# A change to a kernel

A Trainium2 kernel in raw Bass. Each change is traced through the code before it is run; then its result is given, and at the end why.

## The inputs

From the reference program:

~~~python
D_MODEL = 1024
BATCH = 1
SEQ = 1024
DEPTH = 2
DEC_BATCH = 8
DEC_SEQ = 1
PAST_LEN = 256
PAGE_SIZE = 128
MLSTM_HEADS = 4
MLSTM_DV = D_MODEL // 2 // MLSTM_HEADS
MLSTM_DK = MLSTM_DV // 2
MLSTM_CHUNK = 128
FOX_HEADS = 8
FOX_DH = D_MODEL // 2 // FOX_HEADS
Q_BLOCK = 128
RWKV_DH = 64
RWKV_HEADS = D_MODEL // RWKV_DH
RWKV_DECAY_RANK = 64
RWKV_A_RANK = 64
RWKV_G_RANK = 128
FFN_HIDDEN = -(-8 * D_MODEL // (3 * 256)) * 256
EPS = 1e-6
GN_EPS = 64e-5
IN_SIZES = (MLSTM_HEADS * MLSTM_DK, MLSTM_HEADS * MLSTM_DK, MLSTM_HEADS * MLSTM_DV, MLSTM_HEADS * MLSTM_DV,
            MLSTM_HEADS, MLSTM_HEADS, FOX_HEADS * FOX_DH, FOX_HEADS * FOX_DH, FOX_HEADS * FOX_DH, FOX_HEADS)
IN_COLS = sum(IN_SIZES)
MIX_WIDTH = MLSTM_HEADS * MLSTM_DV + FOX_HEADS * FOX_DH
kernel_name = 'mlstm_fox_rwkv7_hybrid_step'
~~~

The reference program's inputs, by name, type and shape:

~~~text
x_prompt: float32 [1, 1024, 1024]
x_sample: float32 [8, 1, 1024]
cache_fox_k: float32 [1, 20, 128, 8, 64]
cache_fox_v: float32 [1, 20, 128, 8, 64]
cache_fox_lf: float32 [1, 20, 128, 8]
state_mlstm_c: float32 [1, 8, 4, 64, 128]
state_mlstm_n: float32 [1, 8, 4, 64]
state_mlstm_m: float32 [1, 8, 4]
state_rwkv_s: float32 [1, 8, 16, 64, 64]
state_rwkv_shift: float32 [1, 8, 1024]
page_table: int32 [8, 2]
norm_g: float32 [2, 4, 1024]
hyb_w_in: float32 [1, 1024, 3088]
mlstm_i_bias: float32 [1, 4]
mlstm_f_bias: float32 [1, 4]
mlstm_out_g: float32 [1, 512]
fox_f_bias: float32 [1, 8]
hyb_w_out: float32 [1, 1024, 1024]
rwkv_mix: float32 [1, 6, 1024]
rwkv_w_r: float32 [1, 1024, 1024]
rwkv_w_k: float32 [1, 1024, 1024]
rwkv_w_v: float32 [1, 1024, 1024]
rwkv_w_o: float32 [1, 1024, 1024]
rwkv_w0: float32 [1, 1024]
rwkv_w1: float32 [1, 1024, 64]
rwkv_w2: float32 [1, 64, 1024]
rwkv_a0: float32 [1, 1024]
rwkv_a1: float32 [1, 1024, 64]
rwkv_a2: float32 [1, 64, 1024]
rwkv_g1: float32 [1, 1024, 128]
rwkv_g2: float32 [1, 128, 1024]
rwkv_k_k: float32 [1, 1024]
rwkv_k_a: float32 [1, 1024]
rwkv_r_k: float32 [1, 16, 64]
rwkv_ln_w: float32 [1, 1024]
rwkv_ln_b: float32 [1, 1024]
ffn_w_gate: float32 [2, 1024, 2816]
ffn_w_up: float32 [2, 1024, 2816]
ffn_w_down: float32 [2, 2816, 1024]
~~~

## The kernel

This version passes the check below. Parts that the changes do not touch are left out, as marked.

~~~python
import math
from contextlib import ExitStack
import numpy as np
import concourse.bass as bass
from concourse import mybir
F32 = mybir.dt.float32
F32R = mybir.dt.float32r
I32 = mybir.dt.int32
ALU = mybir.AluOpType
ACT = mybir.ActivationFunctionType
AX = mybir.AxisListType
P = 128
D = 1024
TP = 1024
NS = 8
T = TP + NS
KT = D // P
# ... lines 18 to 28 left out
FH, DH = 8, 64
RH = 16
NPAGES, PAGE = 2, 128
BIG = 1.0e30
START = 1
LN2 = math.log(2.0)
class Steps:
    def __init__(self, sem, names):
        self.sem, self.names = sem, list(names)
    def __getitem__(self, name):
        return self.names.index(name) + 1
    def of(self, name, n):
        return n * len(self.names) + self[name]
    def chain(self, eng, ins, name, n=None):
        ins.then_inc(self.sem, 1)
        eng.wait_ge(self.sem, (self[name] if n is None else self.of(name, n)) + START)
class Order:
    def __init__(self, sem, names, ahead, first, end, items):
        self.sem, self.value, self.done = sem, {}, 0
# ... lines 48 to 57 left out
def decoder_step(nc, io):
    with ExitStack() as ctx:
# ... lines 60 to 65 left out
        def sb(name, shape, dt=F32):
            return nc.alloc_sbuf_tensor_at(name, shape, dt, offset=take(4 * int(np.prod(shape[1:]))))
        sems = []
        def sem(name):
            sems.append(ctx.enter_context(nc.semaphore(name)))
            return sems[-1]
# ... lines 72 to 74 left out
        def dram(name, shape):
            return nc.dram_tensor(name, shape, F32, kind="Internal").ap()
        ident = sb("ident", [P, P])
        ones = sb("ones", [P, P])
        base_xT = take(KT * T * 4)
        xT = nc.alloc_sbuf_tensor_at("xT", [P, KT, T], F32, offset=base_xT)
# ... lines 81 to 87 left out
        EPS_C, ONE_C, SHIFT_C, GN_C = (cst[:, i:i + 1] for i in range(4))
        SIZE = {"hl": 2 * KT * T * 4, "o": KT * T * 4, "h": KT * T * 4, "s": 5 * T * 4}
        base = {r: take(n) for r, n in SIZE.items()}
        small = [take(544), 544]
        def at(region, name, shape, offset, dt=F32):
# ... lines 93 to 109 left out
        ROW = T * 4
# ... lines 111 to 115 left out
        sq = at("s", "sq", [P, 2, T], 0)
# ... lines 117 to 122 left out
        PS = ctx.enter_context(nc.psum_tensor("PS", [P, 8, 512], F32))
# ... lines 124 to 185 left out
        def load_x_sync(sp):
# ... lines 187 to 191 left out
            for name, shape in (("norm_g", "l i (k p) -> (l i k) p"), ("rwkv_mix", "o i (k p) -> (o i k) p"),
# ... lines 193 to 195 left out
                src = io[name].rearrange(shape or "o (k p) -> (o k) p", **({"h": 2} if "h d" in shape else {"p": P}))
# ... lines 197 to 230 left out
        def x_copy(eng_copy, half, t):
            src = PS[:, 2 * (t % 2) + half, :].rearrange("p (k n) -> p k n", k=4)
# ... lines 233 to 353 left out
        def load_w(sp, u, k, src, dst=None):
# ... lines 355 to 384 left out
        def load_pairs(sp, name, pairs, w, c0=0, k_off=0):
# ... lines 386 to 389 left out
        def store_scalar(act, name, pairs, dst, row0, s0, func=ACT.Copy, k_off=0):
# ... lines 391 to 528 left out
        def gates_gpsimd(pool):
# ... lines 530 to 538 left out
            pool.affine_select(out=mask_st[:, :], in_=mask_st[:, :], compare_op=ALU.is_ge, fill=BIG,
                               base=0, pattern=[[1, P]], channel_multiplier=-1).then_inc(gp, 1)
            pool.affine_select(out=mask_ts[:, :], in_=mask_ts[:, :], compare_op=ALU.is_ge, fill=-BIG,
                               base=0, pattern=[[-1, P]], channel_multiplier=1).then_inc(gp, 1)
# ... lines 543 to 640 left out
        BH = NS * MH
# ... lines 642 to 649 left out
        def packer(region, start=0):
            off = [start]
            def put(name, shape, dt=F32):
                a = off[0]
                off[0] += (4 * int(np.prod(shape[1:])) + 31) // 32 * 32
                places[name] = (region, a, off[0])
                return at(region, name, shape, a, dt)
            return put
        put = packer("h", 9216)
# ... lines 659 to 664 left out
        put = packer("o", 28992)
        d_h, d_hn, d_sq = put("d_h", [BH, DV]), put("d_hn", [BH, DV]), put("d_sq", [BH, DV])
        put = packer("o", 31040)
# ... lines 668 to 673 left out
        put = packer("h", 1024)
# ... lines 675 to 737 left out
        def sample_gpsimd(pool):
# ... lines 739 to 741 left out
            EP.chain(pool, pool.affine_select(out=d_tri[:, :], in_=ones[:, :], compare_op=ALU.is_ge, fill=0.0,
                                              base=-1, pattern=[[-1, P]], channel_multiplier=1), "tri")
            for name, base, m in (("s1", 0, 1), ("s2", R4 - 1, -1)):
                EP.chain(pool, pool.affine_select(out=d_spread[:, :], in_=d_spread[:, :], compare_op=ALU.is_ge, fill=0.0,
                                                  base=base, pattern=[[m, P]], channel_multiplier=-m * R4), name)
            for name, base, m in (("g1", 0, 1), ("g2", R4 - 1, -1)):
                EP.chain(pool, pool.affine_select(out=d_gather[:, :], in_=d_gather[:, :], compare_op=ALU.is_ge, fill=0.0,
                                                  base=base, pattern=[[-m * R4, BH]], channel_multiplier=m), name)
# ... lines 750 to 786 left out
        def sample_vector(dve, x):
            c = lambda ins, name: EV.chain(dve, ins, name)
            tt, ts, stt = nc.vector.tensor_tensor, nc.vector.tensor_scalar, nc.vector.scalar_tensor_tensor
# ... lines 790 to 812 left out
                c(nc.vector.tensor_reduce(d_par[:, DV:DV + 1], d_t4[:, :], AX.X, ALU.add), "ns")
# ... lines 814 to 824 left out
                dve.wait_ge(EA.sem, EA["rs"] + START)
# ... lines 826 to 831 left out
        def hybrid_sync(sp):
            def weights(t):
# ... lines 834 to 1002 left out
        def hybrid_vector(dve):
            tt, stt = nc.vector.tensor_tensor, nc.vector.scalar_tensor_tensor
# ... lines 1005 to 1209 left out
        def fox_tensor(pe):
# ... lines 1211 to 1213 left out
            def turn_kv(p, n, h):
                ring_free(pe, f"{n}{p}.{h}")
                src = (fx_in_v if n == "v" else fx_in_k)[p % 2]
# ... lines 1217 to 1332 left out
        def fox_scalar(act):
            def keep_kv(p, n, h):
                name = f"{n}{p}.{h}"
                dst = (fx_vt if n == "v" else fx_kt)[p % 2]
# ... lines 1337 to 1402 left out
        def fox_vector(dve):
# ... lines 1404 to 1420 left out
            def sample(j):
                c = lambda ins, name: FV.chain(dve, ins, name)
                tt, ts, stt = nc.vector.tensor_tensor, nc.vector.tensor_scalar, nc.vector.scalar_tensor_tensor
# ... lines 1424 to 1501 left out
        rw = dram("rw", [6 * D, T])
        RW = {n: i * D for i, n in enumerate("rkvsag")}
        mix2 = dram("mix2", [D, T])
# ... lines 1505 to 1511 left out
        NZ = 4
# ... lines 1513 to 1515 left out
        z_out = [sem(f"z_out{i}") for i in range(NZ)]
        xkeep = dram("xkeep", [P, KT * T])
        MIXES = (("w", 1), ("a", 4), ("g", 5), ("r", 0), ("k", 2), ("v", 3))
        LORA = (("w", "wa", slice(0, 64), ACT.Tanh, "s"), ("a", "wa", slice(64, 128), ACT.Copy, "a"),
# ... lines 1520 to 1610 left out
        def mixes_tensor(pe):
            def tile(n, u, k, full, also=lambda kt: None):
                pe.wait_ge(w_split[u], k + 1 + START)
                pe.wait_ge(psum_free[u], k + START)
                for kt in range(KT):
                    pe.wait_ge(act_ready, KT * (R0 + n) + kt + 1 + START)
                    for part, (w, x) in enumerate(((w_hi, act_hi), (w_hi, act_lo), (w_lo, act_hi))):
                        for c in range(NCH):
                            mm = nc.tensor.matmul(PS[:, 3 * u + c, 0:CH], w[:, u, kt, :], x[:, kt, CH * c:CH * c + CH],
                                                  start=(kt == 0 and part == 0), stop=(kt == KT - 1 and part == 2))
                    mm.then_inc(full if kt == KT - 1 else act_used, 1)
                    also(kt)
            def second(n, j):
                rows = LORA[n][2]
# ... lines 1625 to 1664 left out
        def mixes_scalar(act):
# ... lines 1666 to 1671 left out
            def first(n):
                m, pair, rows, func, _ = LORA[n]
# ... lines 1674 to 1684 left out
            def rounded(n):
                rows = LORA[n][2]
# ... lines 1687 to 1692 left out
            def keep(n, j):
# ... lines 1694 to 1700 left out
                dst = chunks(z_st[q % NZ][:, :])
# ... lines 1702 to 1753 left out
        def mixes_vector(dve):
            h0, a0 = KT * made(R0), KT * R0
            for g in range(KT * len(MIXES) + 1):
# ... lines 1757 to 1764 left out
                if g >= 1:
# ... lines 1766 to 1771 left out
                    if 1 <= n <= 3 and k == 1:
                        rows = LORA[n - 1][2]
                        dve.wait_ge(lora_hi_ready, n + START)
                        nc.vector.tensor_tensor(lora_lo[rows, :], lora[rows, :], lora_hi[rows, :].bitcast(F32), ALU.subtract).then_inc(lora_ready, 1)
        C0 = math.exp(-0.5)
        NG = 2
        GP = RH // 2 // NG
        GH = 2 * GP
        ITEMS = NT * NG
# ... lines 1781 to 1783 left out
        arenas = {"xT": [base_xT, base_xT + KT * ROW], "regions": [base["hl"], base["s"] + 3 * ROW], "weights": [slots["w_hi"], slots["w_lo"] + 2 * KT * P * 4]}
        def room(name, shape, arena="regions"):
            offset, end = arenas[arena]
            arenas[arena][0] += (4 * int(np.prod(shape[1:])) + 31) // 32 * 32
            assert arenas[arena][0] <= end, (name, arenas[arena][0] - end)
            return nc.alloc_sbuf_tensor_at(name, shape, F32, offset=offset)
# ... lines 1790 to 1799 left out
        t_V, t_B, t_K = (room(f"t_{n}", [P, slots_, W4]) for n, slots_ in (("V", 3), ("B", 2), ("K", 2)))
        g_N, g_AK, g_RB, g_RK = (room(f"g_{n}", [P, 2, GH, P]) for n in ("N", "AK", "RB", "RK"))
        i_nc, i_C = room("i_nc", [P, GH, 32]), room("i_C", [P, 5, GH, 32])
        i_X, i_T = room("i_X", [P, 2, 2, GH, 32]), room("i_T", [P, GH, 32])
        i_XT, i_Xa, i_T64 = room("i_XT", [P, GH, P]), room("i_Xa", [P, GH, DH]), room("i_T64", [P, GH, DH])
        q_rhs, q_u = room("q_rhs", [P, 2, GP, DH]), room("q_u", [P, 2, GP, DH])
        q_S = room("q_S", [P, NG, 2, GP, DH])
        q_y, q_sq, q_rs = (room(f"q_{n}", [P, GP, P], "weights") for n in ("y", "sq", "rs"))
        q_o = room("q_o", [P, 2, GP, P], "weights")
        m_reset = room("m_reset", [P, GP, P], "xT")
        m_strict, m_incl, m_bd64, m_cen, m_bd32 = (room(f"m_{n}", [P, P], "xT") for n in ("strict", "incl", "bd64", "cen", "bd32"))
# ... lines 1811 to 1824 stand in the diff
        BA = Order(sem("sc_act"), "t:s sq:s pe0:s iP:s D:n t4:i ln:s rs:s ysq:o t8:i yln:o yrs:o t16:i tV:s nc:s n:s t32:i tB:s w21:i x21:i t64:i y:n f:s tK:s t2:s rkc:s", AHEAD, -2, ITEMS + 1, ITEMS)
        BV = Order(sem("sc_dve"), "cs:s mid:s cc:s dm:n xs2:i x2:i rhs:n ss:s xs4:i x4:i u:n kkn:s A:s xs8:i x8:i yn:o st:n S:n B:s xs16:i x16:i K:s ct:s xi:s xt:s ak:s bv:s rb:s tr:i", AHEAD, -2, ITEMS + 1, ITEMS)
        BP = Order(sem("sc_pe"), "pAS:n pT4:i pkk:s pcen:o pX4:i pU:n pT8:i pvar:o pX8:i pBU:n ptV:s pT16:i pX16:i pN:s pT32:i pY:n pX32:i pAK:s ptB:s pT64:i pbon:s pRB:s pX64:i ptK:s pT2:s pRK:s pX2:s", AHEAD, -2, ITEMS + 1, ITEMS)
# ... lines 1828 to 1834 stand in the diff
        quad = lambda i: slice(32 * i, 32 * i + 32)
        item = lambda n: (n // NG, n % NG)
# ... lines 1837 to 1839 left out
        def per_pair(name, g):
            return vecs[:, VEC[name] + GP * g:VEC[name] + GP * g + GP].rearrange("p (q o) -> p q o", o=1).broadcast_to([P, GP, P])
        def per_col(name):
# ... lines 1843 to 1848 stand in the diff
            for i in range(NZ):
                sp.wait_ge(z_out[i], 16 * 24 // NZ + START)
            for u in range(2):
                sp.wait_ge(stored[u], 16 * (S0 + 8) + START)
            for k in range(-4, ITEMS + 1):
                n, o = k + 4, k - 1
                if n < ITEMS:
                    c, g = item(n)
                    part = lambda name: tile(rw[RW[name] + W4 * g:RW[name] + W4 * g + W4, P * c:P * c + P])
# ... lines 1858 to 1864 left out
                            sp.wait_ge(stored[u], 16 * (S0 + 8 + GP // 2 * (g + 1)) + START)
                    for name in "vg":
# ... lines 1867 to 1878 stand in the diff
                    sp.dma_start(tile(mix2[W4 * g:W4 * g + W4, P * c:P * c + P]), q_o[:, o % 2, :, :]).then_inc(out_st[o % 2], 16)
            for g in range(NG):
                sp.wait_ge(SC["s_copied"], g + 1 + START)
                sp.dma_start(io["p_rwkv_s"][0, 0, GH * g:GH * g + GH].rearrange("h v k -> v h k"),
                             s_kept[g].rearrange("v (h k) -> v h k", k=DH)).then_inc(SC["s_out"], 16)
# ... lines 1884 to 1890 stand in the diff
            for m in (2, 4, 8, 16, 32, 64):
                view = d_bd[m][:, :].rearrange("p (q i) -> p q i", i=m)
                GM.chain(pool, pool.affine_select(out=view, in_=ones[:, :].rearrange("p (q i) -> p q i", i=m), compare_op=ALU.is_ge, fill=0.0,
                                                  base=0, pattern=[[-m, P // m], [0, m]], channel_multiplier=1), f"bd{m}a")
                GM.chain(pool, pool.affine_select(out=view, in_=view, compare_op=ALU.is_ge, fill=0.0,
                                                  base=m - 1, pattern=[[m, P // m], [0, m]], channel_multiplier=-1), f"bd{m}b")
            GM.chain(pool, pool.affine_select(out=m_strict[:, :], in_=ones[:, :], compare_op=ALU.is_ge, fill=0.0,
                                              base=-1, pattern=[[1, P]], channel_multiplier=-1), "strict")
        def levels_gpsimd(pool):
# ... lines 1900 to 1903 left out
            GM.chain(pool, pool.affine_select(out=m_incl[:, :], in_=ones[:, :], compare_op=ALU.is_ge, fill=0.0,
                                              base=0, pattern=[[1, P]], channel_multiplier=-1), "incl")
# ... lines 1906 to 1908 left out
        def masks_vector(dve):
            tt, ts = nc.vector.tensor_tensor, nc.vector.tensor_scalar
# ... lines 1911 to 1916 left out
        def scan_gpsimd(pool):
# ... lines 1918 to 1920 left out
            pool.sem_inc(SC["region"], 1)
            GM.chain(pool, pool.memset(q_S[:, :, 0, :, :], 0.0), "S")
            for k in range(-2, ITEMS + 1):
                s, i, o = k + 2, k + 1, k - 1
                if s < ITEMS:
# ... lines 1926 to 1929 left out
                        pool.wait_ge(BV.sem, BV.of("kkn", s - 1))
# ... lines 1931 to 1938 left out
                    tt(f_kp[:, :, :], f_in["k"][:, x, :, :], f_t[:, :, :], ALU.mult).then_inc(BG.sem, BG.turn("kp", s))
                    pool.wait_ge(BG.sem, BG.of("kp", s))
                    tt(f_rk[:, :, :], f_rk[:, :, :], f_kp[:, :, :], ALU.mult).then_inc(BG.sem, BG.turn("rk", s))
# ... lines 1942 to 1945 left out
                    tt(f_R[:, s % 3, :, :], f_in["r"][:, x, :, :], f_Pe[:, :, 1:P + 1], ALU.mult).then_inc(BG.sem, BG.turn("R", s))
                    pool.wait_ge(BV.sem, BV.of("kkn", s))
                    if s:
# ... lines 1949 to 1955 stand in the diff
                    pool.wait_ge(BV.sem, BV.of("yn", o))
                    if o >= 2:
# ... lines 1958 to 1960 left out
                    tt(q_o[:, o % 2, :, :], q_o[:, o % 2, :, :], f_e[:, o % 4, :, :], ALU.add).then_inc(BG.sem, BG.turn("o", o))
                if 0 <= i < ITEMS:
# ... lines 1963 to 1965 left out
                    spread = lambda w, blocks: i_X[:, i % 2, w, :, :].rearrange("p h (r t) -> p h r t", r=1).broadcast_to([P, GH, blocks, 32])
# ... lines 1967 to 1969 left out
                if s < ITEMS:
                    g, x = s % NG, s % 2
                    bv = f_e[:, s % 4, :, :]
                    pool.wait_ge(BV.sem, BV.of("bv", s))
                    pool.wait_ge(in_b[s % 2], 32 * (s // 2 + 1) + START)
                    tt(bv, bv, per_pair("rwkv_ln_b", g), ALU.add).then_inc(BG.sem, BG.turn("ea", s))
# ... lines 1976 to 1979 left out
        def scan_tensor(pe):
# ... lines 1981 to 2006 left out
            for k in range(-2, ITEMS + 1):
# ... lines 2008 to 2010 left out
                S = q_S[:, n % NG, (n // NG) % 2, :, :]
# ... lines 2012 to 2016 left out
                        pe.wait_ge(BV.sem, BV.of("S", n - 1))
# ... lines 2018 to 2030 left out
                    pe.wait_ge(BA.sem, BA.of("sq", s))
# ... lines 2032 to 2034 left out
                        pe.wait_ge(ZV.sem, ZV["ss"] + START)
                    if k == 3:
                        pe.wait_ge(ZV.sem, ZV["bv"] + START)
# ... lines 2038 to 2046 left out
                    pe.wait_ge(BV.sem, BV.of("tr", n))
# ... lines 2048 to 2063 left out
                        pe.wait_ge(BV.sem, BV.of("ss", s))
# ... lines 2065 to 2081 left out
                        pe.wait_ge(BV.sem, BV.of("ss", s))
# ... lines 2083 to 2141 left out
                    pe.wait_ge(BG.sem, BG.of("rk", s))
                    pe.wait_ge(BA.sem, BA.of("tB", s))
                    sums(m_bd64, f_rk, 4).then_inc(BP.sem, BP.turn("pbon", s))
                    pe.wait_ge(BG.sem, BG.of("R", s))
# ... lines 2146 to 2154 left out
                    pe.wait_ge(BV.sem, BV.of("bv", s))
# ... lines 2156 to 2162 left out
                        pe.wait_ge(BV.sem, BV.of("tr", i))
# ... lines 2164 to 2167 left out
                        pe.wait_ge(ZA.sem, ZA["sq"] + START)
                        mm(PS[:, 4, 0:8 * NS], m_bd64[:, :], z_ns[:, :, :].rearrange("p k t -> p (k t)"), start=True, stop=True).then_inc(ZT.sem, 1)
                    else:
                        pe.wait_ge(ZV.sem, ZV["rk"] + START)
                        mm(PS[:, 4, 0:8 * NS], m_bd64[:, :], z_rk[:, :, :].rearrange("p k t -> p (k t)"), start=True, stop=True).then_inc(ZT.sem, 1)
            pe.wait_ge(BV.sem, BV.of("S", ITEMS - 1))
# ... lines 2174 to 2177 left out
        def scan_scalar(act):
            AC = nc.scalar.activation
            nc.scalar.preload_act_table_set("natural_log_exp_and_others")
            act.wait_ge(SC["region"], 1 + START)
            for k in range(-2, ITEMS + 1):
# ... lines 2183 to 2189 left out
                if live_s:
# ... lines 2191 to 2193 left out
                        act.wait_ge(BG.sem, BG.of("kp", s - 1))
# ... lines 2195 to 2198 left out
                    if s:
                        act.wait_ge(BV.sem, BV.of("kkn", s - 1))
                    AC(f_ns[:, :, :], f_kk[:, :, :], ACT.Square).then_inc(BA.sem, BA.turn("sq", s))
                    act.wait_ge(BV.sem, BV.of("cc", s))
                    if s:
                        act.wait_ge(BV.sem, BV.of("A", s - 1))
                        act.wait_ge(BG.sem, BG.of("R", s - 1))
                        act.wait_ge(BV.sem, BV.of("K", s - 1))
                    AC(f_Pe[:, :, 1:P + 1], f_cs[:, :, :], ACT.Exp, scale=-C0)
                    AC(f_Pe[:, :, 0:1], c_mid[:, s % 4, :].rearrange("p (q o) -> p q o", o=1), ACT.Exp, scale=C0).then_inc(BA.sem, BA.turn("pe0", s))
                    AC(f_iP[:, :, :], f_cs[:, :, :], ACT.Exp, scale=C0).then_inc(BA.sem, BA.turn("iP", s))
# ... lines 2210 to 2215 stand in the diff
                if k == 1:
                    act.wait_ge(ZV.sem, ZV["ss"] + START)
                    AC(z_ns[:, :, :], z_ns[:, :, :], ACT.Ln, scale=2.0 ** 20).then_inc(ZA.sem, 1)
                    act.wait_ge(ZA.sem, ZA["ln"] + START)
                    AC(z_ns[:, :, :], z_ns[:, :, :], ACT.Exp, scale=-0.5, bias=SHIFT_C).then_inc(ZA.sem, 1)
                if live_i:
                    keep_T(4)
                if live_s:
                    act.wait_ge(BV.sem, BV.of("ss", s))
                    AC(f_ns[:, :, :], f_ns[:, :, :], ACT.Ln, scale=2.0 ** 20).then_inc(BA.sem, BA.turn("ln", s))
                    act.wait_ge(BA.sem, BA.of("ln", s))
                    AC(f_ns[:, :, :], f_ns[:, :, :], ACT.Exp, scale=-0.5, bias=SHIFT_C).then_inc(BA.sem, BA.turn("rs", s))
# ... lines 2228 to 2269 left out
                if live_s:
# ... lines 2271 to 2273 left out
                    for q in range(GP):
                        ins = AC(f_f[:, s % 4, q, :], f_in["g"][:, x, q, :], ACT.Identity, scale=vec("rwkv_ln_w", GP * g + q))
# ... lines 2276 to 2278 left out
                    keep_T(2)
                    act.wait_ge(BP.sem, BP.of("pRK", s))
                    nc.scalar.copy(g_RK[:, x, :, :], two_banks(0)).then_inc(BA.sem, BA.turn("rkc", s))
# ... lines 2282 to 2287 stand in the diff
            dve.wait_ge(SC["region"], 1 + START)
            for k in range(-2, ITEMS + 1):
                s, i, n, o = k + 2, k + 1, k, k - 1
                live_s, live_i, live_n, live_o = s < ITEMS, 0 <= i < ITEMS, 0 <= n < ITEMS, 0 <= o
                g, x = s % NG, s % 2
                def add_X(m):
                    dve.wait_ge(BP.sem, BP.of(f"pX{m}", i))
                    X, XT = (wide(i_X[:, i % 2, w, :, :]) for w in range(2))
                    tt(X, PS[:, 3, 0:32 * GH], X, ALU.add).then_inc(BV.sem, BV.turn(f"xs{m}", i))
                    dve.wait_ge(BV.sem, BV.of(f"xs{m}", i))
                    nc.vector.transpose(XT, X).then_inc(BV.sem, BV.turn(f"x{m}", i))
                if live_s:
# ... lines 2300 to 2302 left out
                    nc.vector.tensor_tensor_scan(wide(f_cs[:, :, :]), wide(m_reset[:, :, :]), wide(f_in["s"][:, x, :, :]), 0.0, ALU.mult, ALU.add).then_inc(BV.sem, BV.turn("cs", s))
                    dve.wait_ge(BV.sem, BV.of("cs", s))
                    ts(column(c_mid[:, s % 4, :]), f_cs[:, :, P - 1:P], 0.5, None, ALU.mult).then_inc(BV.sem, BV.turn("mid", s))
                    dve.wait_ge(BV.sem, BV.of("mid", s))
                    tt(f_cs[:, :, :], f_cs[:, :, :], column(c_mid[:, s % 4, :]).broadcast_to([P, GP, P]), ALU.subtract).then_inc(BV.sem, BV.turn("cc", s))
                if live_n:
                    if n:
                        dve.wait_ge(BA.sem, BA.of("D", n - 1))
                    if live_s:
                        tt(c_dm[:, :], c_mid[:, n % 4, :], c_mid[:, s % 4, :], ALU.add).then_inc(BV.sem, BV.turn("dm", n))
# ... lines 2313 to 2319 stand in the diff
                    dve.wait_ge(ZT.sem, ZT["ss"] + START)
                    ts(z_ns[:, :, :], PS[:, 4, 0:8 * NS].rearrange("p (k t) -> p k t", t=NS), 1e-24, None, ALU.max).then_inc(ZV.sem, 1)
                if k == 2:
                    dve.wait_ge(ZA.sem, ZA["rs"] + START)
                    ZV.chain(dve, tt(z_kk[:, :, :], z_kk[:, :, :], z_ns[:, :, :], ALU.mult), "kkn")
                    tt(z_b[:, :, :], z_kk[:, :, :], z_in["a"][:, :, :], ALU.mult).then_inc(ZV.sem, 1)
                    dve.wait_ge(ZP.sem, ZP["rk"] + START)
                    tt(z_rk[:, :, :], z_rk[:, :, :], z_kp[:, :, :], ALU.mult).then_inc(ZV.sem, 1)
# ... lines 2328 to 2338 stand in the diff
                if live_i:
                    add_X(4)
                if live_n:
                    dve.wait_ge(BP.sem, BP.of("pU", n))
                    nc.vector.tensor_copy(q_u[:, :, :, :].rearrange("p e q v -> p (e q v)"), PS[:, 6, :]).then_inc(BV.sem, BV.turn("u", n))
                if live_s:
                    dve.wait_ge(BA.sem, BA.of("rs", s))
                    tt(f_kk[:, :, :], f_kk[:, :, :], f_ns[:, :, :], ALU.mult).then_inc(BV.sem, BV.turn("kkn", s))
# ... lines 2347 to 2352 stand in the diff
                    dve.wait_ge(BA.sem, BA.of("yrs", o))
                    tt(q_y[:, :, :], bank(5), q_rs[:, :, :], ALU.mult).then_inc(BV.sem, BV.turn("yn", o))
                if live_n:
# ... lines 2356 to 2358 left out
                    tt(new, PS[:, 7, 0:DH * GP].rearrange("p (q v) -> p q v", v=DH), q_S[:, gn, cn % 2, :, :], ALU.add).then_inc(BV.sem, BV.turn("st", n))
                    dve.wait_ge(BV.sem, BV.of("st", n))
                    dve.wait_ge(BA.sem, BA.of("D", n))
                    tt(new, new, column(c_D[:, n % 2, :]).broadcast_to([P, GP, DH]), ALU.mult).then_inc(BV.sem, BV.turn("S", n))
                if live_s:
                    dve.wait_ge(BG.sem, BG.of("b", s))
                    dve.wait_ge(BA.sem, BA.of("iP", s))
                    tt(f_B[:, :, :], f_b[:, :, :], f_iP[:, :, :], ALU.mult).then_inc(BV.sem, BV.turn("B", s))
                if live_i:
                    add_X(16)
                if live_s:
                    dve.wait_ge(BG.sem, BG.of("kp", s))
# ... lines 2371 to 2376 stand in the diff
                    dve.wait_ge(BV.sem, BV.of("ct", s))
                    tt(i_X[:, x, 1, :, :], i_C[:, 0, :, :], every(m_ic, GH), ALU.add).then_inc(BV.sem, BV.turn("xi", s))
                    dve.wait_ge(BV.sem, BV.of("xi", s))
# ... lines 2380 to 2385 left out
                    tt(f_e[:, s % 4, :, :], bank(4), f_in["v"][:, x, :, :], ALU.mult).then_inc(BV.sem, BV.turn("bv", s))
                    dve.wait_ge(BP.sem, BP.of("pRB", s))
                    tt(g_RB[:, x, :, :], two_banks(0), every(m_incl, GH), ALU.mult).then_inc(BV.sem, BV.turn("rb", s))
# ... lines 2389 to 2480 stand in the diff
        y_stored = sem("y_stored")
        def y_tensor(pe):
            pe.wait_ge(x_ready, 4 * KT + START)
            for t in range(NT + 1):
                for half in range(2):
# ... lines 2486 to 2488 left out
                    for k in range(4):
                        mm = nc.tensor.transpose(PS[0:n, half, P * k:P * k + P], xT[:, 4 * half + k, P * t:P * t + n], ident[:, :])
# ... lines 2491 to 2511 left out
        def _(sp):
# ... lines 2513 to 2522 left out
            out_weights(sp, "out0", w_out, range(1, 4))
            ffn_sync(sp, 0)
            shift_sync(sp)
# ... lines 2526 to 2532 stand in the diff
            ffn_sync(sp, 1)
            y_sync(sp)
        @block.gpsimd
# ... lines 2536 to 2549 left out
        def _(pe):
# ... lines 2551 to 2558 left out
            ffn_tensor(pe, 0, 2)
            stats_tensor(pe, 3)
            stats_tensor(pe, 4)
# ... lines 2562 to 2568 stand in the diff
            ffn_tensor(pe, 1, 10)
            stats_tensor(pe, 7)
            y_tensor(pe)
        @block.scalar
        def _(act):
# ... lines 2574 to 2581 left out
            stats_scalar(act, 2, xT, lambda eng, k: eng.wait_ge(x_ready, 0 * KT + k + 1 + START))
            split_scalar(act, 2)
            ffn_scalar(act, 0, 3)
            stats_scalar(act, 4, xT, lambda eng, k: eng.wait_ge(x_ready, 1 * KT + k + 1 + START))
# ... lines 2586 to 2592 stand in the diff
            split_scalar(act, 10)
            ffn_scalar(act, 1, 7)
            y_copy(act, 0, nc.scalar.copy)
        @block.vector
        def _(dve):
# ... lines 2598 to 2608 left out
            ffn_vector(dve, 0, 2, 3)
            add_normed_vector(dve, 3, 1)
# ... lines 2611 to 2617 stand in the diff
            split_vector(dve, 10, normed(dve, 6))
            ffn_vector(dve, 1, 10, 7)
            add_normed_vector(dve, 7, 3)
            y_copy(dve, 1, nc.vector.tensor_copy)
_INS = ['x_prompt', 'x_sample', 'cache_fox_k', 'cache_fox_v', 'cache_fox_lf', 'state_mlstm_c', 'state_mlstm_n',
    'state_mlstm_m', 'state_rwkv_s', 'state_rwkv_shift', 'page_table', 'norm_g', 'hyb_w_in', 'mlstm_i_bias',
    'mlstm_f_bias', 'mlstm_out_g', 'fox_f_bias', 'hyb_w_out', 'rwkv_mix', 'rwkv_w_r', 'rwkv_w_k', 'rwkv_w_v',
    'rwkv_w_o', 'rwkv_w0', 'rwkv_w1', 'rwkv_w2', 'rwkv_a0', 'rwkv_a1', 'rwkv_a2', 'rwkv_g1', 'rwkv_g2',
    'rwkv_k_k', 'rwkv_k_a', 'rwkv_r_k', 'rwkv_ln_w', 'rwkv_ln_b', 'ffn_w_gate', 'ffn_w_up', 'ffn_w_down']
# ... lines 2627 to 2632 left out
def kernel(**inputs):
# ... lines 2634 to 2638 left out
    arrays, io = {}, {}
    for name in _INS:
        a = _np.ascontiguousarray(inputs[name])
        arrays[f"in_{name}_dram"] = a
        io[name] = nc.dram_tensor(f"in_{name}_dram", a.shape, _mybir.dt.from_np(a.dtype), kind="ExternalInput").ap()
    for i, (name, shape) in enumerate(_OUTS):
        io[name] = nc.dram_tensor(f"out_{i}_dram", shape, _mybir.dt.float32, kind="ExternalOutput").ap()
# ... lines 2646 to 2648 left out
~~~

## The check

Each version is built for the chip and then run in the instruction-level simulator with its race detector on. The run must end, and the outputs must be finite and agree with the reference within bounds. A version can fail by a data race, a semaphore race, a deadlock, NaN or inf, wrong values, a read of memory that it has not written, or a refusal by the build. The simulator fills memory that was never written with NaN and refuses most reads of bytes that still belong to an earlier tile.

## Change 1, to the kernel above

~~~diff
--- before.py
+++ after.py
@@ -1811,14 +1811,29 @@
         m_lev, m_ic = room("m_lev", [P, 5, 32], "xT"), room("m_ic", [P, 32], "xT")
         c_mid, c_dm, c_D = room("c_mid", [P, 4, GP]), room("c_dm", [P, GP]), room("c_D", [P, 2, GP])
         c_oka = room("c_oka", [P, 8], "xT")
-        z_in = {n: room(f"z_{n}", [P, 8, NS]) for n in "rkav"}
-        z_kk, z_ns, z_b, z_kp, z_rk, z_bv = (room(f"z_{n}", [P, 8, NS]) for n in "kk ns b kp rk bv".split())
+        z_in = {n: room(f"z_{n}", [P, 8, NS]) for n in "ka"}
+        z_ns, z_rk = room("z_ns", [P, 8, NS]), room("z_rk", [P, 8, NS])
+        EN = "srvgpkbewl"
+        z_all = room("z_all", [P, len(EN), 8, NS], "xT")
+        z_in.update({n: z_all[:, EN.index(n), :, :] for n in "srvg"})
+        z_kp, z_kk, z_b, z_bv, z_lnw, z_lnb = (z_all[:, EN.index(n), :, :] for n in "pkbewl")
+        HD, VP = RH * NS, 4
+        VR = DH // VP
+        e_t = room("e_t", [HD, VR, DH], "weights")
+        e_S = room("e_S", [HD, DH, DH])
+        arenas["regions"][1] = base["s"] + SIZE["s"]
+        e_tr, e_all = room("e_tr", [P, len(EN), 2, 32]), room("e_all", [HD, len(EN), DH])
+        e_sa, e_y, e_sq, e_yt = (room(n, [HD, DH], "weights") for n in ("e_sa", "e_y", "e_sq", "e_yt"))
+        e_mu, e_var, e_ln, e_rs = (room(n, [HD, 1], "weights") for n in ("e_mu", "e_var", "e_ln", "e_rs"))
+        R = {n: e_all[:, i, :] for i, n in enumerate(EN)}
+        e_S_in, e_rows_in, e_out = sem("e_S_in"), sem("e_rows_in"), sem("e_out")
+        QA = Steps(sem("e_act"), "w sq ln rs".split())
+        QV = Steps(sem("e_dve"), [f"{x}.{v}" for v in range(VP) for x in "ta sa sw sb s1 vk s2 tr y".split()] + "mu1 mu2 yc yw yb ye yg yt".split())
         s_kept = [buf[half(0), :, :, :].rearrange("v e q k -> v (e q k)") for buf in (q_rhs, q_u)]
         d_bd = {m: nc.alloc_sbuf_tensor_at(f"d_bd{m}", [P, P], F32, offset=free_at["v"] + 2048 + 512 * i) for i, m in enumerate((2, 4, 8, 16))}
         d_lev = {m: nc.alloc_sbuf_tensor_at(f"d_lev{m}", [P, P], F32, offset=free_at["g"] + 512 * i) for i, m in enumerate((1, 2, 4, 8, 16))}
         d_bd[1], d_bd[32], d_bd[64] = ident, m_bd32, m_bd64
-        rsam = dram("rsam", [4, D, NS])
-        SC = {n: sem(f"sc_{n}") for n in "region s_out z_in z_out s_turned s_copied".split()}
+        SC = {n: sem(f"sc_{n}") for n in "region s_out z_in s_turned s_copied".split()}
         in_a, in_b, out_st = ([sem(f"sc_{n}{x}") for x in range(2)] for n in ("in_a", "in_b", "out_st"))
         AHEAD = {"s": 2, "i": 1, "n": 0, "o": -1}
         BG = Order(sem("sc_pool"), "kk0:s rrk:s kp:s rk:s R:s b:s be:o o:o xad:i diag:i ea:s e:s rkm:s", AHEAD, -2, ITEMS + 1, ITEMS)
@@ -1828,7 +1843,7 @@
         ZP = Steps(sem("z_pool"), "kk rk".split())
         ZA = Steps(sem("z_act"), "sq ln rs".split())
         ZT = Steps(sem("z_pe"), "ss bon".split())
-        ZV = Steps(sem("z_dve"), "k1 kp ss kkn b rk bv".split())
+        ZV = Steps(sem("z_dve"), "lnw lnb k1 kp ss kkn b rk bv tr".split())
         GM = Steps(sem("b_masks"), [f"bd{m}{x}" for m in (2, 4, 8, 16, 32, 64) for x in "ab"] + ["strict"] + [f"{x}{m}" for m in (1, 2, 4, 8, 16) for x in ("lev", "up")]
                    + "incl cen ones reset S".split())
         VM = Steps(sem("b_ic_done"), "i0 l0 l1 l2 l3 l4 cen oka".split())
@@ -1843,6 +1858,8 @@
             return vecs[:, VEC[name]:VEC[name] + 8].rearrange("p (k o) -> p k o", o=1).broadcast_to([P, 8, NS])
         def every(mask, n):
             return mask[:, :].rearrange("p (o t) -> p o t", o=1).broadcast_to([P, n, mask.shape[1]])
+        def state_rows(state, j):
+            return state[0].rearrange("b (kb k4 e) v k -> kb e k4 b (v k)", kb=2, e=2)[j // 2, j % 2]
         def scan_sync(sp):
             tile = lambda ap: ap.rearrange("(q p) t -> p q t", p=P)
             sp.wait_ge(VM.sem, len(VM.names) + START)
@@ -1867,12 +1884,21 @@
                         sp.dma_start(f_in[name][:, n % 2, :, :], part(name)).then_inc(in_b[n % 2], 16)
                 if n == 1:
                     sp.wait_ge(SC["region"], 1 + START)
-                    for name in "rkav":
+                    for name in "rkavsg":
                         sp.dma_start(z_in[name][:, :, :], tile(rw[RW[name]:RW[name] + D, TP:T])).then_inc(SC["z_in"], 16)
-                if k == 4:
-                    sp.wait_ge(ZV.sem, ZV["bv"] + START)
-                    for i, src in enumerate((z_kp, z_kk, z_b, z_bv)):
-                        sp.dma_start(tile(rsam[i]), src[:, :, :]).then_inc(SC["z_out"], 16)
+                if k == 1:
+                    for j in range(4):
+                        sp.dma_start(e_S[32 * j:32 * j + 32, :, :], state_rows(io["state_rwkv_s"], j)).then_inc(e_S_in, 16)
+                if k == 5:
+                    sp.wait_ge(ZV.sem, ZV["tr"] + START)
+                    for q in range(4):
+                        for kb in range(2):
+                            sp.dma_start(e_all[64 * kb + 32 * (q // 2):64 * kb + 32 * (q // 2) + 32, :, 32 * (q % 2):32 * (q % 2) + 32],
+                                         e_tr[32 * q:32 * q + 32, :, kb, :]).then_inc(e_rows_in, 16)
+                if k == ITEMS - 1:
+                    sp.wait_ge(QV.sem, QV[f"s2.{VP - 1}"] + START)
+                    for j in range(4):
+                        sp.dma_start(state_rows(io["s_rwkv_s"], j), e_S[32 * j:32 * j + 32, :, :]).then_inc(e_out, 16)
                 if o >= 0:
                     c, g = item(o)
                     sp.wait_ge(BG.sem, BG.of("o", o))
@@ -1884,7 +1910,12 @@
             sp.wait_ge(SC["s_out"], 16 * NG + START)
             for x in range(2):
                 sp.wait_ge(out_st[x], 16 * (ITEMS // 2) + START)
-            sp.wait_ge(SC["z_out"], 64 + START)
+            sp.wait_ge(QV.sem, QV["yt"] + START)
+            rows = mix2[:, TP:T].rearrange("(kb k4 e dh r) b -> kb e dh r k4 b", kb=2, k4=4, e=2, dh=2)
+            for j in range(4):
+                for dh in range(2):
+                    sp.dma_start(rows[j // 2, j % 2, dh], e_yt[32 * j:32 * j + 32, 32 * dh:32 * dh + 32].rearrange("r (k b) -> r k b", b=NS)).then_inc(e_out, 16)
+            sp.wait_ge(e_out, 16 * 12 + START)
         def blocks_gpsimd(pool):
             for i in range(NZ):
                 pool.wait_ge(z_out[i], 16 * 24 // NZ + START)
@@ -1949,7 +1980,7 @@
                         pool.wait_ge(BV.sem, BV.of("B", s - 1))
                     tt(f_b[:, :, :], f_kk[:, :, :], f_in["a"][:, x, :, :], ALU.mult).then_inc(BG.sem, BG.turn("b", s))
                 if k == -1:
-                    pool.wait_ge(SC["z_in"], 64 + START)
+                    pool.wait_ge(SC["z_in"], 96 + START)
                     tt(z_kk[:, :, :], z_in["k"][:, :, :], per_col("rwkv_k_k"), ALU.mult).then_inc(ZP.sem, 1)
                     tt(z_rk[:, :, :], z_in["r"][:, :, :], per_col("rwkv_r_k"), ALU.mult).then_inc(ZP.sem, 1)
                 if 0 <= o:
@@ -2210,6 +2241,14 @@
                 if live_n:
                     act.wait_ge(BV.sem, BV.of("dm", n))
                     AC(c_D[:, n % 2, :], c_dm[:, :], ACT.Exp, scale=-C0).then_inc(BA.sem, BA.turn("D", n))
+                if k == 6:
+                    act.wait_ge(e_rows_in, 16 * 8 + START)
+                    AC(R["s"], R["s"], ACT.Exp, scale=-C0).then_inc(QA.sem, 1)
+                if k == ITEMS - 1:
+                    act.wait_ge(QV.sem, QV["yc"] + START)
+                    QA.chain(act, AC(e_sq[:, :], e_y[:, :], ACT.Square, accum_out=e_var[:, :]), "sq")
+                    QA.chain(act, AC(e_ln[:, :], e_var[:, :], ACT.Ln, scale=1.0 / DH, bias=GN_C), "ln")
+                    QA.chain(act, AC(e_rs[:, :], e_ln[:, :], ACT.Exp, scale=-0.5), "rs")
                 if k == 0:
                     act.wait_ge(ZP.sem, ZP["kk"] + START)
                     AC(z_ns[:, :, :], z_kk[:, :, :], ACT.Square).then_inc(ZA.sem, 1)
@@ -2282,6 +2321,52 @@
             for g in range(NG):
                 act.wait_ge(SC["s_turned"], g + 1 + START)
                 nc.scalar.copy(s_kept[g], PS[0:DH, 6 + g, :]).then_inc(SC["s_copied"], 1)
+        def sample_update(dve, j):
+            if not 0 <= j < 9 * VP:
+                return
+            tt = nc.vector.tensor_tensor
+            v, o = divmod(j, 9)
+            rows = slice(VR * v, VR * v + VR)
+            S, t = e_S[:, rows, :], e_t[:, :, :]
+            by_k = lambda ap: ap.rearrange("p (o k) -> p o k", o=1).broadcast_to([HD, VR, DH])
+            by_v = lambda ap: ap[:, rows].rearrange("p (v o) -> p v o", o=1).broadcast_to([HD, VR, DH])
+            c = lambda ins, name: QV.chain(dve, ins, f"{name}.{v}")
+            if j == 0:
+                dve.wait_ge(e_S_in, 64 + START)
+                dve.wait_ge(e_rows_in, 16 * 8 + START)
+                dve.wait_ge(QA.sem, QA["w"] + START)
+            if o == 0:
+                c(tt(t, S, by_k(R["k"]), ALU.mult), "ta")
+            if o == 1:
+                c(nc.vector.tensor_reduce(e_sa[:, rows], t, AX.X, ALU.add), "sa")
+            if o == 2:
+                c(tt(S, S, by_k(R["s"]), ALU.mult), "sw")
+            if o == 3:
+                c(tt(t, by_v(e_sa), by_k(R["b"]), ALU.mult), "sb")
+            if o == 4:
+                c(tt(S, S, t, ALU.subtract), "s1")
+            if o == 5:
+                c(tt(t, by_v(R["v"]), by_k(R["p"]), ALU.mult), "vk")
+            if o == 6:
+                c(tt(S, S, t, ALU.add), "s2")
+            if o == 7:
+                c(tt(t, S, by_k(R["r"]), ALU.mult), "tr")
+            if o == 8:
+                c(nc.vector.tensor_reduce(e_y[:, rows], t, AX.X, ALU.add), "y")
+        def sample_mean(dve):
+            c = lambda ins, name: QV.chain(dve, ins, name)
+            c(nc.vector.tensor_reduce(e_mu[:, :], e_y[:, :], AX.X, ALU.add), "mu1")
+            c(nc.vector.tensor_scalar(e_mu[:, :], e_mu[:, :], 1.0 / DH, None, ALU.mult), "mu2")
+            c(nc.vector.tensor_scalar(e_y[:, :], e_y[:, :], e_mu[:, :], None, ALU.subtract), "yc")
+        def sample_norm(dve):
+            tt = nc.vector.tensor_tensor
+            c = lambda ins, name: QV.chain(dve, ins, name)
+            dve.wait_ge(QA.sem, QA["rs"] + START)
+            c(tt(e_y[:, :], e_y[:, :], R["w"], ALU.mult), "yw")
+            c(nc.vector.scalar_tensor_tensor(e_y[:, :], e_y[:, :], e_rs[:, :], R["l"], ALU.mult, ALU.add), "yb")
+            c(tt(e_y[:, :], e_y[:, :], R["e"], ALU.add), "ye")
+            c(tt(e_y[:, :], e_y[:, :], R["g"], ALU.mult), "yg")
+            c(nc.vector.transpose(e_yt[:, :], e_y[:, :]), "yt")
         def scan_vector(dve):
             tt, ts, stt = nc.vector.tensor_tensor, nc.vector.tensor_scalar, nc.vector.scalar_tensor_tensor
             column = lambda ap: ap.rearrange("p (q o) -> p q o", o=1)
@@ -2313,7 +2398,9 @@
                     else:
                         nc.vector.tensor_copy(c_dm[:, :], c_mid[:, n % 4, :]).then_inc(BV.sem, BV.turn("dm", n))
                 if k == -1:
-                    dve.wait_ge(SC["z_in"], 64 + START)
+                    dve.wait_ge(SC["z_in"], 96 + START)
+                    ZV.chain(dve, nc.vector.tensor_copy(z_lnw[:, :, :], per_col("rwkv_ln_w")), "lnw")
+                    ZV.chain(dve, nc.vector.tensor_copy(z_lnb[:, :, :], per_col("rwkv_ln_b")), "lnb")
                     ZV.chain(dve, stt(z_kp[:, :, :], z_in["a"][:, :, :], 1.0, per_col("rwkv_k_a"), ALU.subtract, ALU.mult), "k1")
                     ZV.chain(dve, stt(z_kp[:, :, :], z_kp[:, :, :], 1.0, z_in["k"][:, :, :], ALU.add, ALU.mult), "kp")
                 if k == 1:
@@ -2328,11 +2415,18 @@
                 if k == 3:
                     dve.wait_ge(ZT.sem, ZT["bon"] + START)
                     tt(z_bv[:, :, :], PS[:, 4, 0:8 * NS].rearrange("p (k t) -> p k t", t=NS), z_in["v"][:, :, :], ALU.mult).then_inc(ZV.sem, 1)
+                if k == 4:
+                    dve.wait_ge(ZV.sem, ZV["bv"] + START)
+                    nc.vector.transpose(e_tr[:, :, :, :].rearrange("p n c r -> p (n c r)"), z_all[:, :, :, :].rearrange("p n k t -> p (n k t)")).then_inc(ZV.sem, 1)
+                if k == ITEMS - 1:
+                    sample_mean(dve)
                 if live_i:
                     add_X(2)
+                sample_update(dve, 4 * (k - 6))
                 if live_n:
                     dve.wait_ge(BP.sem, BP.of("pAS", n))
                     nc.vector.tensor_copy(q_rhs[:, :, :, :].rearrange("p e q v -> p e (q v)"), PS[:, 6:8, 0:DH * GP]).then_inc(BV.sem, BV.turn("rhs", n))
+                sample_update(dve, 4 * (k - 6) + 1)
                 if live_s:
                     dve.wait_ge(BP.sem, BP.of("pkk", s))
                     ts(f_ns[:, :, :], bank(4), 1e-24, None, ALU.max).then_inc(BV.sem, BV.turn("ss", s))
@@ -2347,6 +2441,9 @@
                     dve.wait_ge(BV.sem, BV.of("kkn", s))
                     dve.wait_ge(BA.sem, BA.of("pe0", s))
                     stt(f_A[:, x, :, :], f_kk[:, :, :], -1.0, f_Pe[:, :, 0:P], ALU.mult, ALU.mult).then_inc(BV.sem, BV.turn("A", s))
+                sample_update(dve, 4 * (k - 6) + 2)
+                if k == ITEMS - 1:
+                    sample_norm(dve)
                 if live_i:
                     add_X(8)
                 if live_o:
@@ -2371,6 +2468,7 @@
                     if s:
                         dve.wait_ge(BP.sem, BP.of("pRK", s - 1))
                     tt(f_K[:, :, :], f_kp[:, :, :], f_iP[:, :, :], ALU.mult).then_inc(BV.sem, BV.turn("K", s))
+                    sample_update(dve, 4 * (k - 6) + 3)
                     dve.wait_ge(BA.sem, BA.of("nc", s))
                     tt(i_C[:, :, :, :], i_nc[:, :, :].rearrange("p (o h) t -> p o h t", o=1).broadcast_to([P, 5, GH, 32]),
                        m_lev[:, :, :].rearrange("p l (o t) -> p l o t", o=1).broadcast_to([P, 5, GH, 32]), ALU.mult).then_inc(BV.sem, BV.turn("ct", s))
@@ -2389,92 +2487,6 @@
                 if live_i:
                     dve.wait_ge(BP.sem, BP.of("pX64", i))
                     nc.vector.tensor_copy(i_XT[half(0), :, DH:P], PS[half(0), 3, :].rearrange("p (h t) -> p h t", t=DH)).then_inc(BV.sem, BV.turn("tr", i))
-        QN = "srvgpkbe"
-        HD = RH * NS
-        put = packer("h")
-        e_S, e_t = put("e_S", [HD, DH, DH]), put("e_t", [HD, DH, DH])
-        put = packer("hl")
-        e_fm = put("e_fm", [P, 8, KT, NS])
-        e_tm = put("e_tm", [NS, 8, D])
-        e_rows = {n: put(f"e_{n}", [HD, DH]) for n in QN}
-        e_w, e_sa, e_y, e_sq, e_lnw, e_lnb = (put(n, [HD, DH]) for n in ("e_w", "e_sa", "e_y", "e_sq", "e_lnw", "e_lnb"))
-        e_mu, e_var, e_ln, e_rs = (put(n, [HD, 1]) for n in ("e_mu", "e_var", "e_ln", "e_rs"))
-        e_yT = put("e_yT", [DH, RH, NS])
-        e_fm_in, e_S_in, e_par_in, e_rows_in, e_out = (sem(s) for s in ("e_fm_in", "e_S_in", "e_par_in", "e_rows_in", "e_out"))
-        QT = Steps(sem("e_pe"), "t0 t1 yt".split())
-        QA = Steps(sem("e_act"), "k0 k1 w sq ln rs yk".split())
-        QV = Steps(sem("e_dve"), "ta sa sw sb s1 vk s2 tr y mu1 mu2 yc yw yb ye yg".split())
-        def rwd_sync(sp):
-            tile = lambda ap: ap.rearrange("(k p) t -> p k t", p=P)
-            for i, n in enumerate(QN[0:4]):
-                sp.dma_start(e_fm[:, i, :, :], tile(rw[RW[n]:RW[n] + D, TP:T])).then_inc(e_fm_in, 16)
-            for i in range(4):
-                sp.dma_start(e_fm[:, 4 + i, :, :], tile(rsam[i])).then_inc(e_fm_in, 16)
-            sp.dma_start(e_S[:, :, :], io["state_rwkv_s"][0].rearrange("b h v k -> (b h) v k")).then_inc(e_S_in, 16)
-            for dst, name in ((e_lnw, "rwkv_ln_w"), (e_lnb, "rwkv_ln_b")):
-                for b in range(NS):
-                    sp.dma_start(dst[RH * b:RH * b + RH, :], io[name].rearrange("o (h d) -> (o h) d", d=DH)).then_inc(e_par_in, 16)
-            for r in range(2):
-                sp.wait_ge(QA.sem, QA[f"k{r}"] + START)
-                for i, n in enumerate(QN[4 * r:4 * r + 4]):
-                    sp.dma_start(e_rows[n][:, :], e_tm[:, 4 * r + i, :]).then_inc(e_rows_in, 16)
-            sp.wait_ge(QV.sem, QV["s2"] + START)
-            sp.dma_start(io["s_rwkv_s"][0].rearrange("b h v k -> (b h) v k"), e_S[:, :, :]).then_inc(e_out, 16)
-            sp.wait_ge(QA.sem, QA["yk"] + START)
-            sp.dma_start(mix2[:, TP:T].rearrange("(h d) t -> d h t", d=DH), e_yT[:, :, :]).then_inc(e_out, 16)
-            sp.wait_ge(e_out, 32 + START)
-        def rwd_tensor(pe):
-            for r in range(2):
-                if r:
-                    pe.wait_ge(QA.sem, QA["k0"] + START)
-                pe.wait_ge(e_fm_in, 16 * 8 + START)
-                for i in range(4 * KT):
-                    mm = nc.tensor.transpose(PS[0:NS, i // 4, P * (i % 4):P * (i % 4) + P], e_fm[:, 4 * r + i // KT, i % KT, :], ident[:, :])
-                mm.then_inc(QT.sem, 1)
-            pe.wait_ge(QV.sem, QV["yg"] + START)
-            pe.wait_ge(QA.sem, QA["k1"] + START)
-            nc.tensor.transpose(PS[0:DH, 0, 0:HD], e_y[:, :], ident[:, :]).then_inc(QT.sem, 1)
-        def rwd_scalar(act):
-            for r in range(2):
-                act.wait_ge(QT.sem, QT[f"t{r}"] + START)
-                QA.chain(act, nc.scalar.copy(e_tm[:, 4 * r:4 * r + 4, :].rearrange("p i n -> p (i n)"), PS[0:NS, :, :].rearrange("p b n -> p (b n)")), f"k{r}")
-            act.wait_ge(e_rows_in, 16 * 8 + START)
-            QA.chain(act, nc.scalar.activation(e_w[:, :], e_rows["s"][:, :], ACT.Exp, scale=-C0), "w")
-            act.wait_ge(QV.sem, QV["yc"] + START)
-            QA.chain(act, nc.scalar.activation(e_sq[:, :], e_y[:, :], ACT.Square, accum_out=e_var[:, :]), "sq")
-            QA.chain(act, nc.scalar.activation(e_ln[:, :], e_var[:, :], ACT.Ln, scale=1.0 / DH, bias=GN_C), "ln")
-            QA.chain(act, nc.scalar.activation(e_rs[:, :], e_ln[:, :], ACT.Exp, scale=-0.5), "rs")
-            act.wait_ge(QT.sem, QT["yt"] + START)
-            QA.chain(act, nc.scalar.copy(e_yT[:, :, :], PS[0:DH, 0, 0:HD].rearrange("p (b h) -> p h b", b=NS)), "yk")
-        def rwd_vector(dve):
-            tt, ts, stt = nc.vector.tensor_tensor, nc.vector.tensor_scalar, nc.vector.scalar_tensor_tensor
-            c = lambda ins, name: QV.chain(dve, ins, name)
-            by_k = lambda ap: ap[:, :].rearrange("p (o k) -> p o k", o=1).broadcast_to([HD, DH, DH])
-            by_v = lambda ap: ap[:, :].rearrange("p (v o) -> p v o", o=1).broadcast_to([HD, DH, DH])
-            R = e_rows
-            S, t = e_S[:, :, :], e_t[:, :, :]
-            dve.wait_ge(e_S_in, 16 + START)
-            dve.wait_ge(e_rows_in, 16 * 8 + START)
-            c(tt(t, S, by_k(R["k"]), ALU.mult), "ta")
-            c(nc.vector.tensor_reduce(e_sa[:, :], t, AX.X, ALU.add), "sa")
-            dve.wait_ge(QA.sem, QA["w"] + START)
-            c(tt(S, S, by_k(e_w), ALU.mult), "sw")
-            c(tt(t, by_v(e_sa), by_k(R["b"]), ALU.mult), "sb")
-            c(tt(S, S, t, ALU.subtract), "s1")
-            c(tt(t, by_v(R["v"]), by_k(R["p"]), ALU.mult), "vk")
-            c(tt(S, S, t, ALU.add), "s2")
-            c(tt(t, S, by_k(R["r"]), ALU.mult), "tr")
-            c(nc.vector.tensor_reduce(e_y[:, :], t, AX.X, ALU.add), "y")
-            c(nc.vector.tensor_reduce(e_mu[:, :], e_y[:, :], AX.X, ALU.add), "mu1")
-            c(ts(e_mu[:, :], e_mu[:, :], 1.0 / DH, None, ALU.mult), "mu2")
-            c(ts(e_y[:, :], e_y[:, :], e_mu[:, :], None, ALU.subtract), "yc")
-            dve.wait_ge(QA.sem, QA["sq"] + START)
-            dve.wait_ge(e_par_in, 16 * 2 * NS + START)
-            c(tt(e_y[:, :], e_y[:, :], e_lnw[:, :], ALU.mult), "yw")
-            dve.wait_ge(QA.sem, QA["rs"] + START)
-            c(stt(e_y[:, :], e_y[:, :], e_rs[:, :], e_lnb[:, :], ALU.mult, ALU.add), "yb")
-            c(tt(e_y[:, :], e_y[:, :], R["e"][:, :], ALU.add), "ye")
-            c(tt(e_y[:, :], e_y[:, :], R["g"][:, :], ALU.mult), "yg")
         y_out = at("h", "y_out", [P, NT, D], 0)
         ys_out = at("s", "ys_out", [NS, D], 0)
         y_full, y_free = [sem("y_full0"), sem("y_full1")], [sem("y_free0"), sem("y_free1")]
@@ -2526,7 +2538,6 @@
             mixes_sync(sp)
             scan_sync(sp)
             out_weights(sp, "out1", kt_of("rwkv_w_o"), range(1))
-            rwd_sync(sp)
             mix_sync(sp, 1, mix2, range(4))
             sp.dma_start(xT[:, :, :].rearrange("p k t -> p (k t)"), xkeep[:, :]).then_inc(x_back, 16)
             out_weights(sp, "out1", kt_of("rwkv_w_o"), range(1, 4))
@@ -2562,7 +2573,6 @@
             shift_tensor(pe)
             mixes_tensor(pe)
             scan_tensor(pe)
-            rwd_tensor(pe)
             gemm_tensor(pe, "out1", 4, 9)
             stats_tensor(pe, 5)
             stats_tensor(pe, 6)
@@ -2586,7 +2596,6 @@
             shift_scalar(act)
             mixes_scalar(act)
             scan_scalar(act)
-            rwd_scalar(act)
             mix_split_scalar(act, 9, 1)
             keep_scalar(act, "out1", 5, 9)
             stats_scalar(act, 6, xT, lambda eng, k: eng.wait_ge(x_ready, 2 * KT + k + 1 + START))
@@ -2611,7 +2620,6 @@
             shift_vector(dve)
             mixes_vector(dve)
             scan_vector(dve)
-            rwd_vector(dve)
             mix_split_vector(dve, 9, 1)
             stats_vector(dve, 5)
             add_normed_vector(dve, 5, 2)
~~~

### Trace

1. The hunks, in order.
- Allocation: `z_in` keeps "ka". New `z_all` [128,10,8,8] in "xT" backs s,r,v,g,p,k,b,e,w,l. `e_t` and the small `e_*` go in "weights". `e_S` goes in "regions", whose end then moves to the end of "s", followed by `e_tr` and `e_all`. `QA` and `QV` move up here with new step lists; `rsam` and the `SC` entry `z_out` are dropped.
- `ZV` gains lnw, lnb, tr.
- `state_rows`: a DRAM view [k4, b, (v k)].
- `scan_sync`: six `z_in` loads, four `e_S` loads at k=1, eight `e_tr`→`e_all` DMAs at k=5, the state store at k=ITEMS-1.
- The tail of `scan_sync` stores `e_yt` to `mix2`.
- GpSimd waits for `z_in` at 96.
- ScalarE: Exp at k=6; sq, ln, rs at k=ITEMS-1.
- `sample_update`, `sample_mean`, `sample_norm` are new.
- `scan_vector`: two copies, a transpose at k=4, four `sample_update` calls per trip. The fourth is added after the "K" line, inside `if live_s:`.
- `rwd_*` and their four calls are removed.

2. Constants. `NT` is not printed. TP = 1024 and `y_out` [P, NT, D] give NT = 8, so ITEMS = 8·2 = 16. The GpSimd, TensorE, ScalarE and VectorE loops run k = -2..16, the sync loop k = -4..16. `live_s` is `s < ITEMS` with `s = k + 2`, so it holds for k ≤ 13 only. VP = 4, VR = 16, HD = 128, and `sample_update` has 9·4 = 36 steps, j = 0..35.

3. `z_in` and `ZV` counts. Six DMAs give 96, and both readers wait for `96 + START`. `ZV` increments in VectorE order: lnw=1, lnb=2, k1=3, kp=4 at k=-1; ss=5 at k=1; kkn=6, b=7, rk=8 at k=2; bv=9 at k=3; tr=10 at k=4. This matches the list, and the other engines wait by name. The counts agree.

4. The transpose at k=4 reads all of `z_all`. Is every slot written first? s,r,v,g come by DMA, covered by the wait at k=-1. p is chained, k is chained at "kkn", w and l are chained. b and e are covered by `dve.wait_ge(ZV.sem, ZV["bv"] + START)`, since bv=9 exceeds b=7. The Trainium skill, "VectorE: DVE Perf Modes", states that this transpose works on independent 32×32 blocks. The shape [128, 640] is 4×20 such blocks, SBUF to SBUF, which is legal.

5. Layout. In `z_all`, partition p = 32q + r and column 64n + 32kb + (8·k4 + b). After the block transpose, `e_tr[32q + 8k4 + b, n, kb, r]` holds feature 128k + 32q + r with k = 4kb + k4. The head is 2k + q//2 and d = 32(q%2) + r. The DMA puts it at row 64kb + 32(q//2) + 8k4 + b, column 32(q%2) + r. `state_rows` splits h as (kb k4 e) = 8kb + 2k4 + e = 2k + e, and block j = 2kb + e lands at rows 32j + 8k4 + b. Both layouts name the same head. Eight DMAs give 128 = `16 * 8`; four give `e_S_in` 64.

6. Space and aliasing. `e_S` takes 64·64·4 = 16384 bytes per partition. `e_tr` and `e_all` take 2560 each. The moved end adds 2·ROW = 2·4128 = 8256 bytes. "weights" gains 4096 + 4·256 + 4·32 = 5248 bytes, beside `q_y`, `q_sq`, `q_rs` (2048 each) and `q_o` (4096). The lines with the other arena users and the slot sizes are left out, so no total can be formed and no overlap can be shown.

7. The `sample_update` schedule, by trip. Trips k < 6 give negative j: at k=5 the largest is 4·(-1)+3 = -1, which returns early.
- k=6: j = 0, 1, 2, 3. j=0 waits for `e_S_in`, `e_rows_in` and `QA["w"]`; ScalarE posts w at k=6 before its later waits. `QV` climbs 1, 2, 3, 4.
- k=10: j = 16, 17, 18, 19. These are tr.1, y.1, ta.2, sa.2, with values 17, 18, 19, 20, equal to j+1.
- k=13: j = 28, 29, 30, 31. `live_s` holds (s = 15), so j=31 is issued: s1.3, value 32.
- k=14: j = 32, 33, 34 are issued unconditionally: vk.3=33, s2.3=34, tr.3=35.

8. Is j=35 ever issued? It is 4·(k-6)+3 at k=14. That call has the indentation of `tt(f_K...)` and `dve.wait_ge(BA.sem, BA.of("nc", s))`, both under `if live_s:`. At k=14, s = 16 and `s < ITEMS` is false, so the call is skipped. At k=15 the three unconditional calls have j = 36, 37, 38 and return at `if not 0 <= j < 9 * VP`. So "y.3", the `tensor_reduce(e_y[:, 48:64], ...)` that brings `QV` to 36, is never traced. Columns 48..63 of `e_y` get no writer, and `QV` rests at 35 + START = 36.

9. Trip k=15 on VectorE. `if k == ITEMS - 1: sample_mean(dve)` issues `tensor_reduce(e_mu[:, :], e_y[:, :], AX.X, ALU.add)` with no wait for y.3. It reads all 64 columns of `e_y`, of which only 0..47 were written under that name, by y.0, y.1 and y.2. `e_y` is a fresh tensor carved by `room(..., "weights")` from the range starting at `slots["w_hi"]`, which the earlier matmul stages used for `w_hi` and `w_lo`. So columns 48..63 still hold bytes written under an earlier tensor's name, or nothing at all. The simulator refuses most reads of bytes that still belong to an earlier tile, a `tensor_reduce`'s included.

10. What follows if that read were let through. The chain increments `QV` to 36 + START, then `wait_ge(QV.sem, QV["mu1"] + START)` asks for 37 + START. Only VectorE increments `QV`, so it stops for good. ScalarE waits for "yc", and the sync queue never gets past its wait for "o" of item 14, which needs VectorE's later "yn": a deadlock. This comes one instruction after the read of step 9, so the read is met first.

11. Remaining places. The state store at sync k=15 waits for s2.3 = 34, reached at VectorE k=14; tr.3 only reads `e_S`, so the two readers do not conflict. `e_out` counts 4 + 8 DMAs = `16 * 12`. `sample_norm` waits for rs before overwriting `e_y`, and rs is chained after sq, the reader. The `e_yt` store moves a block-transposed [32, 32] piece to feature 128(4kb+k4) + 64e + 32dh + r, matching step 5. The removed `rwd_*` blocks take the waits on `QT`, `e_fm_in` and `e_par_in` with their producers; the `e_out` wait before `mix_sync` is kept inside `scan_sync`.

12. Weighing. The skipped j=35 is certain on every schedule. It has two effects in order: a read of `e_y[:, 48:64]` that was never written under that name, then a wait on `QV` that is one short for ever. The arena asserts and possible overlaps in step 6 rest on lines that are left out. The forecast is a refused read of stale memory at the "mu1" reduce in trip k=15, with the deadlock directly behind it as the second candidate.

Verdict before the run: it reads memory that it has not written, or goes out of bounds (chance of passing: 2 in 100).

### Result

The version read memory that it had not written, or went out of bounds.

~~~text
RuntimeError: Attempt to read data for sbuf tensor e_y_265 (id: 222) accessed memory that's potentially conflicting with
  - w_lo_54 (line 85, 
~~~

## Trying a fix

Steps 8 and 9 found this fault: j=35 ("y.3") is never issued, so "mu1" reads unwritten columns 48..63 of `e_y`, the message's e_y_265 against w_lo_54; the message is cut there. A repair can issue j=35 at k=14, outside `if live_s:`.

~~~diff
--- before.py
+++ after.py
@@ -2464,4 +2464,5 @@
                 if live_i:
                     add_X(16)
+                sample_update(dve, 4 * (k - 6) + 3)
                 if live_s:
                     dve.wait_ge(BG.sem, BG.of("kp", s))
@@ -2469,5 +2470,4 @@
                         dve.wait_ge(BP.sem, BP.of("pRK", s - 1))
                     tt(f_K[:, :, :], f_kp[:, :, :], f_iP[:, :, :], ALU.mult).then_inc(BV.sem, BV.turn("K", s))
-                    sample_update(dve, 4 * (k - 6) + 3)
                     dve.wait_ge(BA.sem, BA.of("nc", s))
                     tt(i_C[:, :, :, :], i_nc[:, :, :].rearrange("p (o h) t -> p o h t", o=1).broadcast_to([P, 5, GH, 32]),
~~~

The fourth call now runs on every trip, so k=14 issues j=35 after tr.3. `QV` reaches 36 + START before "mu1", and all 64 columns of `e_y` are written. Trip k=15 passes j=39, which returns early. The call moves only past waits and the independent `f_K` product, so no count changes. The remaining risk is a second fault in the tail, `sample_norm`, the `e_yt` store or wrong values, which the first run never reached. Chance of passing: 88 in 100.

The patched version passed the check.

The run confirms that issuing j = 35 at k = 14 clears the refused read, and that the later chain, the `e_yt` store and the outputs pass; the patched version was not run on a chip. The patch cures the fault. It gives up no part of the change and adds no wait: the call only moves ahead of the `kp` and `pRK` waits and of the `f_K` product, which shares no data with it.

## Why change 1 failed

`sample_update` has 9·VP = 36 steps, j = 0..35, and each must be issued once, on a trip where the guard around its call holds. This rule comes from the code. Before the change the same work stood in `rwd_vector`, straight-line code after the scan with no trip guard.

A chip would be harmed too (not run). It would read old bytes of the "weights" arena, and since only VectorE increments `QV`, the wait for `QV["mu1"] + START` = 38 would stop at 37 for ever.

The trace in hindsight. The forecast was right, by the real cause. Step 8 decided it, and step 9 named the read that was refused. Step 2 inferred NT = 8 from `TP` and `y_out`, since `NT` is not printed; the result fits. Step 6 left space and overlaps open on left-out lines; the patched version keeps the same allocations and passes, which settles both for the simulator. The deadlock of step 10 is absent from the patched version, because the same moved line restores the missing increment.

To carry over. When a fixed list of numbered steps is spread over the trips of a pipelined loop, find the trip of each step number, the last above all, and test the guard (`live_s` and the like) around each call at that trip. A skipped step loses both its write and its semaphore increment.
